# A change to a kernel

A Trainium2 kernel in Tile for eight cores. Each change is traced through the code before it is run; then its result is given, and at the end why.

## The inputs

From the reference program:

~~~python
D_MODEL = 1024
BATCH = 1
SEQ = 2048
DEPTH = 1
CHUNK = 64
A_HEADS = 4
A_HEAD_DIM = 64
A_WIDTH = A_HEADS * A_HEAD_DIM
SGU_BLOCK = 128
B_WIDTH = 256
CONV_WIDTH = 31
C_HEADS = 8
C_HEAD_DIM = 64
C_WIDTH = C_HEADS * C_HEAD_DIM
DECAY_LORA = 64
ICLR_LORA = 64
MIX_WIDTH = A_WIDTH + B_WIDTH + C_WIDTH
PLE_DIM = 256
C_SHIFT_COLS = 3 * C_WIDTH + DECAY_LORA + ICLR_LORA
IN_COLS = 3 * A_WIDTH + 3 * B_WIDTH + C_SHIFT_COLS + C_WIDTH
RMS_EPS = 1e-6
LN_EPS = 1e-5
GN_EPS = 64e-5
DECAY_SCALE = math.exp(-0.5)
kernel_name = "hybrid_sgu_conformer_rwkv7_stream"
_drawn_inputs = setup_float32
def setup_float32(seed: int = 0) -> dict:
    key = jax.random.key(0)
    ks = jax.random.split(key, 40)
    f32 = jnp.float32
    def nrm(k, shape, scale):
        return jax.random.normal(k, shape, f32) * scale
    def gain(k, shape):
        return 1.0 + 0.05 * jax.random.normal(k, shape, f32)
    L = DEPTH
    return {
        'x': nrm(ks[0], (BATCH, SEQ, D_MODEL), 1.0),
        'p': nrm(ks[1], (DEPTH, BATCH, SEQ, PLE_DIM), 1.0),
        'pre_norm_g': gain(ks[2], (L, D_MODEL)),
        'w_in': nrm(ks[3], (L, D_MODEL, IN_COLS), D_MODEL ** -0.5),
        'sgu_ln_g': gain(ks[4], (L, A_WIDTH)),
        'sgu_ln_b': nrm(ks[5], (L, A_WIDTH), 0.01),
        'sgu_w': nrm(ks[6], (L, A_HEADS, SGU_BLOCK, SGU_BLOCK), SGU_BLOCK ** -0.5),
        'sgu_b': 1.0 + nrm(ks[7], (L, A_HEADS, SGU_BLOCK), 0.1),
        'conv_w': nrm(ks[8], (L, CONV_WIDTH, B_WIDTH), CONV_WIDTH ** -0.5),
        'conv_b': nrm(ks[9], (L, B_WIDTH), 0.01),
        'conv_ln_g': gain(ks[10], (L, B_WIDTH)),
        'conv_ln_b': nrm(ks[11], (L, B_WIDTH), 0.01),
        'pw_w': nrm(ks[12], (L, B_WIDTH, B_WIDTH), B_WIDTH ** -0.5),
        'pw_b': nrm(ks[13], (L, B_WIDTH), 0.01),
        'shift_mu': jax.random.uniform(ks[14], (L, C_SHIFT_COLS), f32),
        'w0': nrm(ks[15], (L, C_WIDTH), 0.5),
        'w_up': nrm(ks[16], (L, DECAY_LORA, C_WIDTH), 0.5 * DECAY_LORA ** -0.5),
        'a0': nrm(ks[17], (L, C_WIDTH), 0.5),
        'a_up': nrm(ks[18], (L, ICLR_LORA, C_WIDTH), 0.5 * ICLR_LORA ** -0.5),
        'k_k': 0.85 + nrm(ks[19], (L, C_WIDTH), 0.05),
        'k_a': gain(ks[20], (L, C_WIDTH)),
        'r_k': nrm(ks[21], (L, C_HEADS, C_HEAD_DIM), 0.1),
        'lnx_g': gain(ks[22], (L, C_WIDTH)),
        'lnx_b': nrm(ks[23], (L, C_WIDTH), 0.01),
        'w_out': nrm(ks[24], (L, MIX_WIDTH, D_MODEL), MIX_WIDTH ** -0.5),
        'post_norm_g': gain(ks[25], (L, D_MODEL)),
        'ple_w': nrm(ks[26], (L, PLE_DIM, D_MODEL), PLE_DIM ** -0.5),
        'ple_gate_w': nrm(ks[27], (L, D_MODEL, D_MODEL), D_MODEL ** -0.5),
        'ple_gate_b': nrm(ks[28], (L, D_MODEL), 0.01),
    }
def setup_float32(seed=0):
    import zlib
    import numpy as np
    out = dict(_drawn_inputs(seed))
    spreads = {}
    factors = {'sgu_ln_g': 4.287,
     'sgu_ln_b': 46.773,
     'conv_b': 8.0,
     'conv_ln_g': 4.609,
     'conv_ln_b': 59.558,
     'pw_b': 40.9,
     'k_k': 64.0,
     'lnx_b': 30.131,
     'ple_gate_b': 43.271,
     'sgu_b': 4.385,
     'w_up': 4.712,
     'k_a': 5.031,
     'lnx_g': 6.005}
    for name, (base, spread) in spreads.items():
        noise = np.random.default_rng([zlib.crc32(name.encode()), seed]).standard_normal(out[name].shape)
        drawn = base * np.exp(spread * noise) if base else spread * noise
        out[name] = __import__('jax').numpy.asarray(drawn.astype(out[name].dtype))
    for name, factor in factors.items():
        out[name] = (out[name] * factor).astype(out[name].dtype)
    return out
def setup_inputs():
    return {k: jnp.asarray(v).astype(jnp.bfloat16) for k, v in setup_float32(0).items()}
~~~

## The kernel

This version passes the check below. Parts that the changes do not touch are left out, as marked.

~~~python
import math
import numpy as np
import ml_dtypes
from concourse import mybir, bass
from concourse.libnrt import get_dma_mask_from_physical, logical_to_physical_core_id, PhysicalAddress
BF = mybir.dt.bfloat16
F32 = mybir.dt.float32
I32 = mybir.dt.int32
A = mybir.ActivationFunctionType
OP = mybir.AluOpType
DS = math.exp(-0.5)
def input_shard_spec():
    return {}
def consts():
    p = np.arange(128)
    c = np.zeros((128, 1664), np.float32)
    c[:, 0:128] = np.eye(128)
    s = (p % 64)[:, None]
    t = np.arange(64)[None, :]
    lt = (s < t).astype(np.float32)
    le = (s <= t).astype(np.float32)
    c[:, 128:192] = -0.5 * lt
# ... lines 23 to 39 left out
def kernel(tc, ins, outs):
    nc = tc.nc
    V, S, G, PE, SY = nc.vector, nc.scalar, nc.gpsimd, nc.tensor, nc.sync
    out = outs[0]
    pid = nc.partition_id()
    RG = [list(range(8))]
# ... lines 46 to 49 left out
    with tc.sbuf_pool(name="sb", bufs=1) as sb, tc.sbuf_pool(name="wk", bufs=2) as wk, \
            tc.sbuf_pool(name="big", bufs=1) as big, \
            tc.psum_pool(name="ps", bufs=4) as pp:
        def T(shape, dt, name):
            return sb.tile(shape, dt, name=name)
        def bank(dt=F32, tag="b"):
            n = 512 if dt == F32 else 1024
            return pp.tile([128, n], dt, name=tag)
        def fbank(dt=F32):
            return bank(dt, "f")
# ... lines 60 to 72 left out
        xh = front.tile([128, 256], BF, name="xh")
        x2 = ins["x"][0]
        mk = T([128, 1], F32, "mk")
        SY.dma_start(out=xh[:], in_=x2[bass.ds((pid * 256 + 2016) % 2048, 32), :].rearrange("t (q c) -> (t q) c", q=4))
        for tt in range(2):
            SY.dma_start(out=xt[:, tt, :], in_=x2[bass.ds(pid * 256 + tt * 128, 128), :])
        SY.dma_start(out=mk[:], in_=msk_d[bass.ds(pid, 1), :].rearrange("o p -> p o"))
        cs_ = T([128, 1664], BF, "cst")
        S.dma_start(out=cs_[:], in_=cst_d[:, :])
        idn = cs_[:, 0:128]
        id64 = cs_[:, 448:512]
        ones_r = cs_[0:1, 704:832]
        rows = {}
        pos = {0: 0, 1: 0, 2: 0}
        def vec(which, q, name, ap, n):
            rows[name] = (which, pos[which])
            vr = (vrA, vrB, vrC)[which]
            q.dma_start(out=vr[pos[which]:pos[which] + n, :], in_=ap)
            pos[which] += n
        def r1(name):
            return ins[name][0].rearrange("(t p) -> t p", p=128)
        vec(0, S, "png", r1("pre_norm_g"), 8)
        vec(0, S, "mu", r1("shift_mu"), 13)
        vec(0, G, "kk", r1("k_k"), 4)
        vec(0, G, "a0", r1("a0"), 4)
        vec(0, G, "ka", r1("k_a"), 4)
        vec(1, G, "cw", ins["conv_w"][0].rearrange("w (t p) -> (w t) p", p=128), 62)
        vec(2, G, "rk", ins["r_k"][0].rearrange("(t h) d -> t (h d)", h=2), 4)
        vec(2, G, "lg", r1("lnx_g"), 4)
        vec(2, G, "lb", r1("lnx_b"), 4)
        vec(2, G, "pwb", r1("pw_b"), 2)
        vec(2, G, "clg", r1("conv_ln_g"), 2)
        vec(2, G, "clb", r1("conv_ln_b"), 2)
        win = ins["w_in"][0].rearrange("(k p) c -> p k c", p=128)
        def wload(name, c0, n, off):
            t = big.tile([128, 8, n], BF, name=name, offset=off * 1024)
            SY.dma_start(out=t[:], in_=win[:, :, c0:c0 + n])
            return t
        wkk = wload("wkk", 2048, 512, 2)
        wl = wload("wl", 3072, 128, 0)
        wup = T([128, 512], BF, "wup")
        SY.dma_start(out=wup[0:64, :], in_=ins["w_up"][0])
        SY.dma_start(out=wup[64:128, :], in_=ins["a_up"][0])
        w0r = T([1, 512], BF, "w0r")
        SY.dma_start(out=w0r[:], in_=ins["w0"][:, :])
        wr = wload("wr", 1536, 512, 10)
        wv = wload("wv", 2560, 512, 18)
        wB = wload("wB", 768, 768, 26)
        sgw = T([128, 4, 128], BF, "sgw")
        SY.dma_start(out=sgw[:], in_=ins["sgu_w"][0].rearrange("h i j -> i h j"))
        sgub = T([1, 512], BF, "sgub")
        SY.dma_start(out=sgub[:], in_=ins["sgu_b"][:, :, :].rearrange("o h i -> o (h i)"))
        convb = T([1, 256], BF, "convb")
        SY.dma_start(out=convb[:], in_=ins["conv_b"][:, :])
        lgB = T([128, 256], BF, "lgB")
        SY.dma_start(out=lgB[:], in_=ins["sgu_ln_g"][0].partition_broadcast(128))
        lbB = T([128, 256], BF, "lbB")
        SY.dma_start(out=lbB[:], in_=ins["sgu_ln_b"][0].partition_broadcast(128))
        wA = wload("wA", 0, 768, 38)
        wg = wload("wg", 3200, 512, 50)
        pww = T([128, 2, 256], BF, "pww")
        SY.dma_start(out=pww[:], in_=ins["pw_w"][0].rearrange("(k p) c -> p k c", p=128))
        pt = T([128, 2, 256], BF, "pt")
        SY.dma_start(out=pt[:], in_=ins["p"][0, 0][bass.ds(pid * 256, 256), :].rearrange("(t p) c -> p t c", p=128))
        wple = T([128, 2, 1024], BF, "wple")
        SY.dma_start(out=wple[:], in_=ins["ple_w"][0].rearrange("(k p) c -> p k c", p=128))
        gateb = T([1, 1024], BF, "gateb")
        SY.dma_start(out=gateb[:], in_=ins["ple_gate_b"][:, :])
        pgB = T([128, 1024], BF, "pgB")
        SY.dma_start(out=pgB[:], in_=ins["post_norm_g"][0].partition_broadcast(128))
        mhalf = T([128, 4], F32, "mhalf")
        V.memset(mhalf[:], -0.5)
        def rsqrt_pool(y, u, n):
            G.tensor_tensor(y, u, mhalf[0:u.shape[0], 0:n], OP.pow)
        def rsqrt(u, shape, name):
            sh = list(shape)
            ti = wk.tile(sh, I32, name=name + "_i")
            y = wk.tile(sh, F32, name=name + "_y")
            a = wk.tile(sh, F32, name=name + "_a")
            full = tuple(slice(None) for _ in sh)
            V.tensor_scalar(ti[full], u.bitcast(I32), 1, None, OP.logical_shift_right)
            V.tensor_scalar(y[full].bitcast(I32), ti[full], -1.0, 1597463007.0, OP.mult, OP.add)
            for _ in range(2):
                V.tensor_tensor(a[full], y[full], y[full], OP.mult)
                V.scalar_tensor_tensor(a[full], a[full], -0.5, u, OP.mult, OP.mult)
                V.scalar_tensor_tensor(y[full], a[full], 1.5, y[full], OP.add, OP.mult)
            return y
        class Fill:
            def __init__(self):
                self.q = []
                self.side = None
            def drain_side(self):
                for _ in self.side:
                    pass
            def add(self, *g):
                self.q.extend(g)
            def go(self, n=1):
                while n > 0 and self.q:
                    if self.side is not None:
                        next(self.side, None)
                    try:
                        n -= next(self.q[0]) or 1.0
                    except StopIteration:
                        self.q.pop(0)
            def flush(self):
                self.go(10 ** 6)
        fill = Fill()
        P = T([128, 4, 4, 66], BF, "P")
        V.memset(P[:, :, :, 0:1], 1.0)
        vtA = T([128, 128], F32, "vtA")
        vtB = T([128, 128], F32, "vtB")
        vtC = T([128, 128], F32, "vtC")
        pvt = bank(BF)
        PE.transpose(pvt[:, 0:128], vrA[:], idn)
        V.tensor_copy(vtA[:], pvt[:, 0:128])
        def col(name, i=0):
            w, c = rows[name]
            return (vtA, vtB, vtC)[w][:, c + i:c + i + 1]
        def colr(name, n):
            w, c = rows[name]
            return (vtA, vtB, vtC)[w][:, c:c + n]
        dv = T([128, 64], F32, "dv")
        doff = {}
        dpos = [0]
        def derive(name, src, n, m, a):
            doff[name] = dpos[0]
            V.tensor_scalar(dv[:, dpos[0]:dpos[0] + n], colr(src, n), m, a, OP.mult, OP.add)
            dpos[0] += n
        def dcol(name, i=0):
            return dv[:, doff[name] + i:doff[name] + i + 1]
# ... lines 203 to 207 left out
        blk4 = front.tile([128, 128], F32, name="blk4")
        V.tensor_copy(blk4[:], cs_[:, 1088:1216])
        junk = front.tile([128, 1024], BF, name="junk")
        junk2 = front.tile([128, 1024], BF, name="junk2")
# ... lines 212 to 220 left out
        rs = T([128, 3], F32, "rs")
        V.tensor_scalar(ms[:, 2:3], pss[:, 0:1], 1.0 / 1024, 1e-6, OP.mult, OP.add)
        V.tensor_scalar(ms[:, 0:2], ss[:, 0:2], 1.0 / 1024, 1e-6, OP.mult, OP.add)
        rsqrt_pool(rs[:], ms[:], 3)
        BD = T([128, 4, 4, 128], BF, "BD")
# ... lines 226 to 229 left out
        xs = front.tile([128, 2, 1024], BF, name="xs")
        xhs = front.tile([128, 256], BF, name="xhs")
# ... lines 232 to 255 left out
        def zT(dst, wt, c0, lo, n):
            for k in range(8):
                PE.matmul(dst, lhsT=wt[:, k, c0:c0 + 128], rhs=hT[:, k, lo:lo + n], start=(k == 0), stop=(k == 7))
        def shifted(dst, wt, c0, mi):
            ps = bank()
            zT(ps[:, 0:257], wt, c0, 31, 257)
            tmp = wk.tile([128, 256], BF, name="shtmp")
            S.activation(tmp[:], ps[:, 0:256], A.Identity, scale=col("mu", mi))
            V.scalar_tensor_tensor(dst, ps[:, 1:257], dcol("omu", mi), tmp[:], OP.mult, OP.add)
        def shifted_ag(dst, wt, c0, mi):
            ps = bank()
            zT(ps[:, 0:257], wt, c0, 31, 257)
            tmp = wk.tile([128, 256], BF, name="shtmp")
            tmq = wk.tile([128, 256], BF, name="shtmq")
            S.activation(tmp[:], ps[:, 0:256], A.Identity, scale=col("mu", mi))
            S.activation(tmq[:], ps[:, 1:257], A.Identity, scale=dcol("omu", mi))
            G.tensor_tensor(dst, tmp[:], tmq[:], OP.add)
        def H(h):
            return slice(h * 64, h * 64 + 64)
        y2 = T([128, 2, 286], BF, "y2")
        cn = T([128, 2, 256], BF, "cn")
        OUT = T([128, 8, 256], BF, "OUT")
        s2 = T([128, 2, 256], BF, "s2")
        vn = T([128, 2, 256], BF, "vn")
        WT = T([128, 4, 128], BF, "WT")
        G1 = T([128, 4, 256], BF, "G1")
        G2 = T([128, 4, 256], BF, "G2")
        pT = T([128, 2, 256], BF, "pT")
        late_t = {}
        vT = T([128, 4, 256], BF, "vT")
        rkp = T([128, 4, 256], BF, "rkp")
        rkm = T([128, 4, 128], BF, "rkm")
        diag = big.tile([128, 2, 31, 128], BF, name="diag", offset=58 * 1024)
        def g_vecs():
            pv2 = fbank(BF)
            PE.transpose(pv2[:, 0:128], vrC[:], idn)
            V.tensor_copy(vtC[:], pv2[:, 0:128])
            derive("lbh", "lb", 4, 0.5, 0.0)
            derive("clgh", "clg", 2, 0.5, 0.0)
            derive("clbh", "clb", 2, 0.5, 0.0)
            for ct in range(4):
                G.tensor_scalar(rkm[:, ct, :], cs_[:, 512:640], col("rk", ct), 0.5, OP.mult, OP.mult)
        def g_diag():
            for ct in range(2):
                for w in range(31):
                    G.tensor_scalar(diag[:, ct, w, :], idn, col("cw", w * 2 + ct), 0.5, OP.mult, OP.mult)
                    if w % 3 == 2:
                        yield
        def ln_tok(dst, src):
            st = wk.tile([128, 6], F32, name="bst")
            mv = wk.tile([128, 2], F32, name="bmv")
            V.bn_stats(st[:], src)
            V.bn_aggr(mv[:], st[:])
            ve = wk.tile([128, 1], F32, name="bve")
            V.tensor_scalar(ve[:], mv[:, 1:2], 1e-5, None, OP.add)
            rr = wk.tile([128, 1], F32, name="brr")
            rsqrt_pool(rr[:], ve[:], 1)
            V.tensor_scalar(dst, src, mv[:, 0:1], rr[:, 0:1], OP.subtract, OP.mult)
        sgb = T([128, 512], BF, "sgb")
        def g_Bz():
            for ct in range(2):
                pv_, pg_ = fbank(), fbank()
                zT(pg_[:, 0:286], wB, 256 + ct * 128, 2, 286)
                yield
                zT(pv_[:, 0:286], wB, ct * 128, 2, 286)
                yield
                th = wk.tile([128, 286], BF, name="th286")
                S.activation(th[:], pg_[:, 0:286], A.Tanh, scale=0.5)
                V.scalar_tensor_tensor(y2[:, ct, :], th[:], 1.0, pv_[:, 0:286], OP.add, OP.mult)
            pgb = fbank()
            for ct in range(2):
                zT(pgb[:, ct * 256:(ct + 1) * 256], wB, 512 + ct * 128, 32, 256)
                yield
            th = wk.tile([128, 512], BF, name="th512")
            S.activation(th[:], pgb[:], A.Tanh, scale=0.5)
            V.scalar_tensor_tensor(sgb[:], th[:], 1.0, pgb[:], OP.add, OP.mult)
        def g_conv():
            fill.drain_side()
            for tt in range(2):
                pc = fbank()
                PE.matmul(pc[:, 0:256], lhsT=ones_r, rhs=convb[:], start=True, stop=False)
                for ct in range(2):
                    for w in range(31):
                        PE.matmul(pc[:, ct * 128:(ct + 1) * 128], lhsT=y2[:, ct, tt * 128 + w:tt * 128 + w + 128],
                                  rhs=diag[:, ct, w, :], start=False, stop=(w == 30 and ct == 1))
                        if w in (9, 20, 30):
                            yield 0.7
                ln_tok(cn[:, tt, :], pc[:, 0:256])
            pb = fbank(BF)
            pcn = pb[:, 0:512].rearrange("p (a t) -> p a t", a=2)
            for ct in range(2):
                for tt in range(2):
                    PE.transpose(pcn[:, ct, tt * 128:(tt + 1) * 128], cn[:, tt, ct * 128:(ct + 1) * 128], idn)
            yield 0.3
            for ct in range(2):
                th = wk.tile([128, 256], BF, name="th256")
                hv = wk.tile([128, 256], BF, name="hv256")
                S.activation(th[:], pcn[:, ct, :], A.Tanh, scale=dcol("clgh", ct), bias=dcol("clbh", ct))
                V.tensor_scalar(hv[:], pcn[:, ct, :], col("clg", ct), col("clb", ct), OP.mult, OP.add)
                V.scalar_tensor_tensor(s2[:, ct, :], th[:], 1.0, hv[:], OP.add, OP.mult)
            yield 0.6
            ppw = fbank()
            for co in range(2):
                for ci in range(2):
                    PE.matmul(ppw[:, co * 256:(co + 1) * 256], lhsT=pww[:, ci, co * 128:(co + 1) * 128], rhs=s2[:, ci, :],
                              start=(ci == 0), stop=(ci == 1))
            yield 0.5
            for ct in range(2):
                tb = wk.tile([128, 256], BF, name="tb256")
                S.activation(tb[:], ppw[:, ct * 256:(ct + 1) * 256], A.Identity, scale=0.5, bias=col("pwb", ct))
                V.scalar_tensor_tensor(OUT[:, 2 + ct, :], tb[:], 0.5, sgb[:, ct * 256:(ct + 1) * 256], OP.mult, OP.mult)
        def g_A():
            pvs = [fbank() for _ in range(2)]
            for tt in range(2):
                for k in range(8):
                    PE.matmul(pvs[tt][:, 0:256], lhsT=hT[:, k, 32 + tt * 128:160 + tt * 128], rhs=wA[:, k, 256:512],
                              start=(k == 0), stop=(k == 7))
                yield
            for tt in range(2):
                ln_tok(vn[:, tt, :], pvs[tt][:, 0:256])
                G.tensor_tensor(vn[:, tt, :], vn[:, tt, :], lgB[:], OP.mult)
                G.tensor_tensor(vn[:, tt, :], vn[:, tt, :], lbB[:], OP.add)
            pb = fbank(BF)
            for h in range(4):
                PE.transpose(pb[:, h * 128:(h + 1) * 128], sgw[:, h, :], idn)
            S.activation(WT[:], pb[:, 0:512].rearrange("p (a t) -> p a t", a=4), A.Copy)
            V.memset(WT[64:128, :, 0:64], 0.0)
            yield 0.3
            pu, pga = fbank(), fbank()
            for ct in range(2):
                zT(pga[:, ct * 256:(ct + 1) * 256], wA, 512 + ct * 128, 32, 256)
                yield
            th = wk.tile([128, 512], BF, name="th512")
            S.activation(th[:], pga[:], A.Tanh, scale=0.5)
            sga = wk.tile([128, 512], BF, name="sg512")
            V.scalar_tensor_tensor(sga[:], th[:], 1.0, pga[:], OP.add, OP.mult)
            for ct in range(2):
                zT(pu[:, ct * 256:(ct + 1) * 256], wA, ct * 128, 32, 256)
                yield
            us = wk.tile([128, 512], BF, name="us512")
            V.scalar_tensor_tensor(us[:], pu[:], 0.5, sga[:], OP.mult, OP.mult)
            pmx = fbank()
            for h in range(4):
                for tt in range(2):
                    o = pmx[H(h % 2), (h // 2) * 256 + tt * 128:(h // 2) * 256 + tt * 128 + 128]
                    PE.matmul(o, lhsT=vn[:, tt, h * 64:(h + 1) * 64], rhs=WT[:, h, :], start=True, stop=False)
                    PE.matmul(o, lhsT=ones_r[:, 0:64], rhs=sgub[:, h * 128:(h + 1) * 128], start=False, stop=True)
            yield
            V.tensor_tensor(OUT[:, 0:2, :].rearrange("p a t -> p (a t)"), pmx[:], us[:], OP.mult)
        def g_gc():
            for g2 in range(2):
                pz, pbn = fbank(), fbank()
                for j in range(2):
                    ct = g2 * 2 + j
                    zT(pz[:, j * 256:(j + 1) * 256], wg, ct * 128, 32, 256)
                    PE.matmul(pbn[:, j * 256:(j + 1) * 256], lhsT=rkm[:, ct, :], rhs=rkp[:, ct, :], start=True, stop=True)
                    yield
                th = wk.tile([128, 512], BF, name="th512")
                S.activation(th[:], pz[:], A.Tanh, scale=0.5)
                sgc = wk.tile([128, 512], BF, name="sg512")
                V.scalar_tensor_tensor(sgc[:], th[:], 1.0, pz[:], OP.add, OP.mult)
                bv = wk.tile([128, 512], BF, name="bv512")
                V.tensor_tensor(bv[:], pbn[:], vT[:, g2 * 2:g2 * 2 + 2, :].rearrange("p a t -> p (a t)"), OP.mult)
                for j in range(2):
                    ct = g2 * 2 + j
                    G.tensor_scalar(G1[:, ct, :], sgc[:, j * 256:(j + 1) * 256], col("lg", ct), 0.5, OP.mult, OP.mult)
                    V.scalar_tensor_tensor(G2[:, ct, :], bv[:, j * 256:(j + 1) * 256], dcol("lbh", ct),
                                           sgc[:, j * 256:(j + 1) * 256], OP.add, OP.mult)
        def g_ple():
            ple = late_t["ple"] = big.tile([128, 2, 1024], BF, name="ple", offset=44 * 1024)
            pb = fbank(BF)
            for k in range(2):
                for tt in range(2):
                    PE.transpose(pb[:, k * 256 + tt * 128:k * 256 + tt * 128 + 128], pt[:, tt, k * 128:(k + 1) * 128], idn)
            S.activation(pT[:], pb[:, 0:512].rearrange("p (a t) -> p a t", a=2), A.Copy, scale=0.5)
            yield 0.3
            for tt in range(2):
                for n in range(2):
                    pl = fbank()
                    for k in range(2):
                        PE.matmul(pl[:], lhsT=pT[:, k, tt * 128:(tt + 1) * 128], rhs=wple[:, k, n * 512:(n + 1) * 512],
                                  start=(k == 0), stop=(k == 1))
                    S.activation(ple[:, tt, n * 512:(n + 1) * 512], pl[:], A.Copy)
                    yield 0.5
        lo_ = T([128, 256], BF, "lora")
        thw = front.tile([128, 2, 512], BF, name="thw")
        PL = T([128, 4, 4], F32, "PL")
        tha = front.tile([128, 4, 256], BF, name="tha")
        iP = front.tile([128, 4, 4, 64], BF, name="iP")
        kT = front.tile([128, 4, 256], BF, name="kT")
        rT = front.tile([128, 4, 256], BF, name="rT")
        sq = front.tile([128, 4, 256], BF, name="sq")
        rie = front.tile([128, 16, 64], BF, name="rie")
        kk = front.tile([128, 4, 256], BF, name="kkn")
        bb = front.tile([128, 4, 256], BF, name="bb")
        mm = front.tile([128, 4, 256], BF, name="mm")
        kp = front.tile([128, 4, 256], BF, name="kp")
        AR = T([128, 4, 4, 2, 64], BF, "AR")
        bh = T([128, 4, 256], BF, "bh")
        kh = T([128, 4, 256], BF, "kh")
        def c4(ap):
            return ap.rearrange("p (c t) -> p c t", c=4)
        for ct in range(4):
            shifted(kT[:, ct, :], wkk, ct * 128, 4 + ct)
            S.activation(sq[:, ct, :], kT[:, ct, :], A.Square, scale=col("kk", ct))
        fill.side = g_diag()
        for _ in range(11):
            next(fill.side)
        shifted(lo_[:], wl, 0, 12)
        S.activation(lo_[0:64, :], lo_[0:64, :], A.Tanh)
# ... lines 466 to 493 left out
            for j in range(2):
                ct = g2 * 2 + j
                for tt in range(2):
                    o = pc_[:, j * 256 + tt * 128:j * 256 + (tt + 1) * 128]
                    PE.matmul(o, lhsT=thw[:, tt, ct * 128:(ct + 1) * 128], rhs=cs_[:, 960:1088], start=True, stop=False)
                    PE.matmul(o, lhsT=ones_r, rhs=cs_[0:1, 1216:1344], start=False, stop=True)
            cv = pc_[:].rearrange("p (j c t) -> p j c t", j=2, c=4)
            gs = slice(g2 * 2, g2 * 2 + 2)
            S.activation(P[:, gs, :, 1:65], cv, A.Exp, scale=-0.5 * DS)
            S.activation(iP[:, gs], cv, A.Exp, scale=0.5 * DS)
            S.activation(PL[:, gs], cv[:, :, :, 63], A.Exp, scale=-0.5 * DS)
        shifted(rT[:, 3, :], wr, 384, 3)
        fill.add(g_Bz(), g_A(), g_conv(), g_gc(), g_ple())
        for ct in range(4):
            G.tensor_scalar(mm[:, ct, :], tha[:, ct, :], dcol("kah", ct), dcol("omka", ct), OP.mult, OP.add)
            G.tensor_tensor(kp[:, ct, :], kT[:, ct, :], mm[:, ct, :], OP.mult)
        for ct in range(4):
            G.tensor_tensor(rkp[:, ct, :], rT[:, ct, :], kp[:, ct, :], OP.mult)
        for ct in range(4):
            pr = bank()
            for tt in range(2):
                PE.matmul(pr[:, tt * 128:(tt + 1) * 128],
                          lhsT=rie[:, tt * 8 + ct * 2:tt * 8 + ct * 2 + 2, :].rearrange("p h d -> p (h d)"), rhs=idn,
                          start=True, stop=True)
            V.scalar_tensor_tensor(kk[:, ct, :], kT[:, ct, :], col("kk", ct), pr[:, 0:256], OP.mult, OP.mult)
            V.scalar_tensor_tensor(bb[:, ct, :], tha[:, ct, :], 1.0, kk[:, ct, :], OP.add, OP.mult)
            V.tensor_tensor(AR[:, ct, :, 0, :], c4(kk[:, ct, :]), P[:, ct, :, 0:64], OP.mult)
            V.tensor_tensor(AR[:, ct, :, 1, :], c4(rT[:, ct, :]), P[:, ct, :, 1:65], OP.mult)
            V.tensor_tensor(c4(bh[:, ct, :]), c4(bb[:, ct, :]), iP[:, ct], OP.mult)
            V.tensor_tensor(c4(kh[:, ct, :]), c4(kp[:, ct, :]), iP[:, ct], OP.mult)
            shifted_ag(vT[:, ct, :], wv, ct * 128, 8 + ct)
        g_vecs()
        front_cm.__exit__(None, None, None)
        fill.go(2)
        mid_cm = tc.sbuf_pool(name="mid", bufs=1, reuse_waits="tile")
        mid = mid_cm.__enter__()
        EV = big.tile([128, 8, 4, 128], BF, name="EV", offset=2 * 1024)
        wo = big.tile([128, 8, 1024], BF, name="wo", offset=10 * 1024)
        SY.dma_start(out=wo[:], in_=ins["w_out"][0].rearrange("(k p) c -> p k c", p=128))
        coll = tc.collective(replica_groups=RG, shared_outs=[EV[:]], sems=1)
        cc = coll.__enter__()
        units = [(ct, hh, cp, q) for ct in range(4) for hh in range(2) for cp in range(2) for q in range(2)]
        def sx(t, u):
            ct, hh, cp, q = u
            return t[H(q), hh, ct * 2 + cp, :]
        def sy(t, u):
            ct, hh, cp, q = u
            return t[H(hh), q, ct * 2 + cp, :]
        def ml_bank(kind, hh, cpair, src):
            pm = bank()
            pmv = pm[:].rearrange("p (b a t) -> p b a t", b=2, a=2)
            for j in range(2):
                ct = cpair * 2 + j
                for c in range(4):
                    PE.matmul(pmv[H(c % 2), j, c // 2, :], lhsT=src[H(hh), ct, c * 64:(c + 1) * 64],
                              rhs=AR[H(hh), ct, c, :, :].rearrange("p a t -> p (a t)"), start=True, stop=True)
            dst = ML[:, cpair * 2:cpair * 2 + 2, hh, :, kind, :]
            m = cs_[:, 128 + kind * 128:256 + kind * 128].unsqueeze(1).unsqueeze(1).to_broadcast([128, 2, 2, 128])
            if kind == 0:
                V.tensor_tensor(dst, pmv, m, OP.mult)
            else:
                S.activation(dst, pmv, A.Copy)
                for j in range(2):
                    d1 = ML[:, cpair * 2 + j, hh, :, 1, :]
                    G.tensor_tensor(d1, d1, cs_[:, 256:384].unsqueeze(1).to_broadcast([128, 2, 128]), OP.mult)
        X = [mid.tile([128, 4, 256], BF, name="X%d" % c) for c in range(4)]
        WU = mid.tile([128, 8, 2, 2, 64], BF, name="WU")
        QT = mid.tile([128, 4, 2, 2, 64], BF, name="QT")
        Vk, Bk, Kk = [mid.tile([128, 2, 4, 128], BF, name=n_) for n_ in ("Vk", "Bk", "Kk")]
        ML = mid.tile([128, 4, 2, 2, 2, 128], BF, name="ML")
        for cpair in range(2):
            for hh in range(2):
                ml_bank(0, hh, cpair, bh)
            fill.go(1)
        chunk_cm = tc.sbuf_pool(name="chunk", bufs=2, reuse_waits="tile")
        chunk = chunk_cm.__enter__()
        NX = chunk.tile([128, 2, 8, 64], BF, name="NX", bufs=1)
        for hh in range(2):
            pm = bank()
            pmv = pm[:].rearrange("p (a t) -> p a t", a=8)
            for ct in range(4):
                for c in range(4):
                    q, cp = c % 2, c // 2
                    PE.matmul(pmv[H(q), ct * 2 + cp, :], lhsT=AR[H(hh), ct, c, 0, :], rhs=bh[H(hh), ct, c * 64:(c + 1) * 64],
                              start=True, stop=True)
            V.tensor_tensor(NX[:, hh], pmv, cs_[:, 384:448].unsqueeze(1).to_broadcast([128, 8, 64]), OP.mult)
        def ml(u, kind, m):
            ct, hh, cp, q = u
            return ML[H(q), ct, hh, cp, kind, m * 64:(m + 1) * 64]
        cpy_i = [0]
        def evac(dst, src):
            cpy_i[0] += 1
            if cpy_i[0] % 3 == 0:
                V.tensor_copy(dst, src)
            else:
                S.activation(dst, src, A.Copy)
        def stage(name, terms, src, stay=False):
            dst = chunk.tile([128, 2, 8, 64], BF, name=name)
            to = src if stay else ("Y" if src == "X" else "X")
            if not stay:
                pb = [bank() for _ in range(2)]
                for u in units:
                    ct, hh, cp, q = u
                    sh, dh = (q, hh) if src == "X" else (hh, q)
                    o = pb[sh][:].rearrange("p (a t) -> p a t", a=8)[H(dh), ct * 2 + cp, :]
                    tl = terms(u)
                    for i, (l, r) in enumerate(tl):
                        PE.matmul(o, lhsT=l, rhs=r, start=(i == 0), stop=(i == len(tl) - 1))
                for b in range(2):
                    evac(dst[:, b], pb[b][:].rearrange("p (a t) -> p a t", a=8))
            else:
                for sh in range(2):
                    for other in range(2):
                        pb1 = bank()
                        pv = pb1[:].rearrange("p (a t) -> p a t", a=8)
                        for u in units:
                            ct, hh, cp, q = u
                            h_, o_ = (q, hh) if src == "X" else (hh, q)
                            if h_ != sh or o_ != other:
                                continue
                            tl = terms(u)
                            for i, (l, r) in enumerate(tl):
                                PE.matmul(pv[H(sh), ct * 2 + cp, :], lhsT=l, rhs=r, start=(i == 0), stop=(i == len(tl) - 1))
                        evac(dst[H(sh), other], pv[H(sh)])
            fill.go(1.5 if src == 'X' else 1)
            return dst
        def half_of(u, lay):
            return u[3] if lay == "X" else u[1]
        fill.go(1)
        for cpair in range(2):
            for hh in range(2):
                ml_bank(1, hh, cpair, kh)
        A_ = lambda u: sx(NX, u)
        AT_ = lambda u: ml(u, 0, 0)
        TT = stage("TT", lambda u: [(A_(u), id64[H(u[3])]), (id64[H(u[3])], id64[H(u[3])])], "X")
        lay = "X"
        A2 = stage("Aq", lambda u: [(AT_(u), A_(u))], "X")
        AT2 = stage("ATq", lambda u: [(A_(u), AT_(u))], "X")
        lay = "Y"
        for m in (2, 4, 8, 16, 32):
            g = sx if lay == "X" else sy
            last = m == 32
            TTn = stage("TT", lambda u: [(g(A2, u), g(TT, u)), (id64[H(half_of(u, lay))], g(TT, u))], lay, stay=last)
            A2n = AT2n = None
            if m < 32:
                A2n = stage("Aq", lambda u: [(g(AT2, u), g(A2, u))], lay)
            if m < 16:
                AT2n = stage("ATq", lambda u: [(g(A2, u), g(AT2, u))], lay)
            TT, A2, AT2 = TTn, A2n, AT2n
            if not last:
                lay = "X" if lay == "Y" else "Y"
        assert lay == "Y"
        def tok_layout(src, dst, rhs, scale):
            for cp in range(2):
                pb = bank()
                pv = pb[:].rearrange("p (b c) -> p b c", b=4)
                for ct in range(4):
                    PE.matmul(pv[:, ct, :], lhsT=src[:, ct, cp * 128:(cp + 1) * 128], rhs=rhs, start=True, stop=True)
                if scale == 1.0:
                    evac(dst[:, cp], pv)
                else:
                    S.activation(dst[:, cp], pv, A.Copy, scale=scale)
        tok_layout(vT, Vk, cs_[:, 832:960], 1.0)
        fill.go(1)
        tok_layout(bh, Bk, idn, 0.5)
        tok_layout(kh, Kk, idn, 1.0)
        fill.go(1)
        def tk(t, u):
            ct, hh, cp, q = u
            return t[H(q), cp, ct, hh * 64:hh * 64 + 64]
        RH = chunk.tile([128, 2, 8, 128], BF, name="RH", bufs=1)
        for hh in range(2):
            pa = bank(BF)
            pv = pa[:].rearrange("p (q a t) -> p q a t", q=2, a=8)
            for ct in range(4):
                for c in range(4):
                    PE.transpose(pv[H(hh), c % 2, ct * 2 + c // 2, :], AR[H(hh), ct, c, 0, :], id64[H(hh)])
            S.activation(RH[H(hh), :, :, 0:64], pv[H(hh)], A.Copy, scale=-1.0)
        pls = [bank() for _ in range(2)]
        for u in units:
            ct, hh, cp, q = u
            o = pls[q][:].rearrange("p (a t) -> p a t", a=8)[H(hh), ct * 2 + cp, :]
            PE.matmul(o, lhsT=ml(u, 1, 0), rhs=tk(Vk, u), start=True, stop=True)
        for q in range(2):
            evac(RH[:, q, :, 64:128], pls[q][:].rearrange("p (a t) -> p a t", a=8))
        fill.go(2)
        for hh in range(2):
            for g4 in range(2):
                pb = bank()
                pv = pb[:].rearrange("p (a t) -> p a t", a=4)
                for s4 in range(4):
                    sl = g4 * 4 + s4
                    for q in range(2):
                        PE.matmul(pv[H(q), s4, :], lhsT=TT[H(hh), q, sl, :], rhs=RH[H(hh), q, sl, :], start=True, stop=True)
                evac(WU[:, g4 * 4:g4 * 4 + 4, :, hh, :], pv.rearrange("p a (j t) -> p a j t", j=2))
        def wu(u, j):
            ct, hh, cp, q = u
            return WU[H(q), ct * 2 + cp, j, hh, :]
# ... lines 692 to 694 left out
        SS = late.tile([128, 8, 4, 64], BF, name="SS")
        V.memset(SS[:, 0], 0.0)
        fill.go(1)
        ARv = AR[:].rearrange("p ct (cp q) two t -> p ct cp q two t", q=2)
        blkm = cs_[:, 512:640].unsqueeze(1).to_broadcast([128, 4, 128])
        def wu2(ct, c, j):
            return WU[H(c % 2), ct * 2 + c // 2, j].rearrange("p h t -> p (h t)")
        def maps(c):
            q, cp = c % 2, c // 2
            pg = bank()
            ph_ = bank()
            for ct in range(4):
                o = pg[:, ct * 128:(ct + 1) * 128]
                PE.matmul(o, lhsT=wu2(ct, c, 0), rhs=Bk[H(q), cp, ct, :], start=True, stop=False)
                for hh in range(2):
                    e_ = cs_[H(q), 1536 - hh * 64:1664 - hh * 64]
                    PE.matmul(o, lhsT=e_, rhs=e_, start=False, stop=(hh == 1))
            for ct in range(4):
                o = ph_[:, ct * 128:(ct + 1) * 128]
                PE.matmul(o, lhsT=Bk[H(q), cp, ct, :], rhs=wu2(ct, c, 1), start=True, stop=False)
                PE.matmul(o, lhsT=Kk[H(q), cp, ct, :], rhs=Vk[H(q), cp, ct, :], start=False, stop=True)
            V.tensor_tensor(BD[:, c], pg[:].rearrange("p (a t) -> p a t", a=4), blkm, OP.mult)
            for hh in range(2):
                S.activation(Hs[H(hh), c, :, H(hh)], ph_[:].rearrange("p (a t) -> p a t", a=4)[H(hh), :, H(hh)], A.Copy)
        def chain(c):
            for g2 in range(2):
                pb = bank()
                for j in range(2):
                    ct = g2 * 2 + j
                    o = pb[:, j * 256:(j + 1) * 256]
                    if c == 0:
                        PE.matmul(o[:, 0:128], lhsT=BD[:, c, ct, :], rhs=idn, start=True, stop=True)
                        PE.matmul(o[:, 128:256], lhsT=idn, rhs=Hs[:, c, ct, :], start=True, stop=True)
                    else:
                        PE.matmul(o, lhsT=BD[:, c, ct, :], rhs=X[c - 1][:, ct, :], start=True, stop=False)
                        PE.matmul(o[:, 128:256], lhsT=idn, rhs=Hs[:, c, ct, :], start=False, stop=True)
                if g2 == 0:
                    V.tensor_tensor(X[c][:, 0:2, :], pb[:].rearrange("p (a t) -> p a t", a=2),
                                    PL[:, 0:2, c:c + 1].to_broadcast([128, 2, 256]), OP.mult)
                else:
                    for j in range(2):
                        S.activation(X[c][:, 2 + j, :], pb[:, j * 256:(j + 1) * 256], A.Copy, scale=PL[:, 2 + j, c:c + 1])
        maps(0)
        maps(1)
        fill.go(1)
        chain(0)
        maps(2)
        fill.go(1)
        chain(1)
        maps(3)
        fill.go(1)
        chain(2)
        fill.go(2)
        chain(3)
        fill.go(2)
        SD = late.tile([128, 4, 128], BF, name="SD")
        pb = bank(BF)
        pv = pb[:, 0:512].rearrange("p (a t) -> p a t", a=4)
        for ct in range(4):
            PE.transpose(pv[:, ct, :], X[3][:, ct, 0:128], idn)
        for hh in range(2):
            S.activation(SD[H(hh), :, 0:64], pv[H(hh), :, hh * 64:hh * 64 + 64], A.Copy)
            V.tensor_copy(SD[H(hh), :, 64:128], X[3][H(hh), :, 128 + hh * 64:192 + hh * 64])
        (sem,) = cc.sems
        n_ = cc.remote_dma_broadcast_einops(EV[:].rearrange("p r a b -> p r (a b)"), SD[:].rearrange("p a b -> p (a b)"),
                                            remote_sem=sem, repeat="R p f -> S p R f")
        cc.wait_inc(sem, n_, acquire=[EV[:]])
        coll.__exit__(None, None, None)
        for q in range(2):
            pq = bank()
            v8 = pq[:].rearrange("p (a t) -> p a t", a=8)
            for u in units:
                if u[3] != q:
                    continue
                ct, hh, cp, _ = u
                PE.matmul(v8[H(hh), ct * 2 + cp, :], lhsT=wu(u, 0), rhs=ml(u, 0, 1), start=True, stop=True)
            V.tensor_tensor(QT[:, :, :, q, :], pq[:].rearrange("p (ct cp t) -> p ct cp t", ct=4, cp=2),
                            ARv[:, :, :, q, 1, :], OP.add)
        Qp = late.tile([128, 4, 2, 2, 64], BF, name="Qp")
        V.tensor_copy(Qp[:, :, 0, 0, :], QT[:, :, 0, 0, :])
# ... lines 775 to 780 left out
        Y0 = [bank() for _ in range(2)]
        for q in range(2):
            yv = Y0[q][:].rearrange("p (a t) -> p a t", a=8)
            for u in units:
                if u[3] != q:
                    continue
                ct, hh, cp, _ = u
                PE.matmul(yv[H(hh), ct * 2 + cp, :], lhsT=wu(u, 1), rhs=ml(u, 0, 1), start=True, stop=False)
                PE.matmul(yv[H(hh), ct * 2 + cp, :], lhsT=tk(Vk, u), rhs=ml(u, 1, 1), start=False, stop=True)
        Yc = late.tile([128, 4, 2, 2, 64], BF, name="Yc")
        for q in range(2):
            S.activation(Yc[:, :, :, q, :], Y0[q][:].rearrange("p (ct cp t) -> p ct cp t", ct=4, cp=2), A.Copy)
        fill.flush()
        wga = big.tile([128, 8, 1024], BF, name="wga", offset=26 * 1024)
        SY.dma_start(out=wga[:], in_=ins["ple_gate_w"][0].rearrange("(k p) c -> p k c", p=128))
        yb = [bank() for _ in range(2)]
        for g2 in range(2):
            for j in range(2):
                ct = g2 * 2 + j
                PE.matmul(yb[g2][:, j * 256:(j + 1) * 256], lhsT=idn, rhs=Yc[:, ct].rearrange("p a b t -> p (a b t)"), start=(j == 0), stop=False)
                for c in range(1, 4):
                    q, cp = c % 2, c // 2
                    PE.matmul(yb[g2][:, j * 256 + c * 64:j * 256 + (c + 1) * 64], lhsT=X[c - 1][:, ct, 128:256], rhs=QT[:, ct, cp, q, :],
                              start=False, stop=False)
        V.tensor_copy(SS[:, 1], EV[:, 0, :, 64:128])
        for j in range(1, 7):
            for hh in range(2):
                pb = bank()
                pv = pb[:, 0:256].rearrange("p (a t) -> p a t", a=4)
                PE.matmul(pv[H(hh)], lhsT=id64[H(hh)], rhs=EV[H(hh), j, :, 64:128], start=True, stop=False)
                for ct in range(4):
                    PE.matmul(pv[H(hh), ct, :], lhsT=EV[H(hh), j, ct, 0:64], rhs=SS[H(hh), j, ct, :], start=False, stop=(ct == 3))
                if hh == 0:
                    V.tensor_copy(SS[H(hh), j + 1], pv[H(hh)])
                else:
                    S.activation(SS[H(hh), j + 1], pv[H(hh)], A.Copy)
        for hh in range(2):
            V.tensor_copy(Sbd[H(hh), :, hh * 64:hh * 64 + 64], SS[H(hh), bass.ds(pid, 1), :, :].rearrange("p o a t -> p (o a) t"))
        ple = late_t["ple"]
        yg = big.tile([128, 4, 256], BF, name="yg", offset=42 * 1024)
        sqy = late.tile([128, 4, 256], BF, name="sqy")
        for g2 in range(2):
            for j in range(2):
                ct = g2 * 2 + j
                PE.matmul(yb[g2][:, j * 256:(j + 1) * 256], lhsT=Sbd[:, ct, :], rhs=Qp[:, ct].rearrange("p a b t -> p (a b t)"), start=False, stop=(j == 1))
            gsl = slice(g2 * 2, g2 * 2 + 2)
            yv2 = yb[g2][:].rearrange("p (a t) -> p a t", a=2)
            S.activation(sqy[:, gsl], yv2, A.Square)
            V.tensor_tensor(yg[:, gsl], yv2, G1[:, gsl], OP.mult)
        pst = bank()
        for tt in range(2):
# ... lines 832 to 834 left out
        va = wk.tile([128, 16], F32, name="gva")
        V.tensor_scalar(va[:], pst[:, 0:16], 64e-5, None, OP.add)
        gr = rsqrt(va[:], [128, 16], "ri")
        def fin(shape, name, off):
            return big.tile(shape, BF, name=name, offset=int(off * 1024))
# ... lines 840 to 846 left out
        EO = [eo.tile([128, 8, 512], BF, name="EO%d" % i) for i in range(4)]
# ... lines 848 to 857 left out
        for tt in range(2):
            tsl = slice(tt * 128, (tt + 1) * 128)
            pr_ = bank()
            for ct in range(4):
                PE.matmul(pr_[:, ct * 128:(ct + 1) * 128], lhsT=gre[:, tt * 8 + ct * 2:tt * 8 + ct * 2 + 2, :].rearrange("p a b -> p (a b)"),
                          rhs=idn, start=True, stop=True)
            t1 = fin([128, 4, 128], "gt1%d" % tt, tt)
            V.tensor_tensor(t1[:], pr_[:].rearrange("p (a t) -> p a t", a=4), yg[:, :, tsl], OP.mult)
            V.tensor_tensor(OUT[:, 4:8, tsl], t1[:], G2[:, :, tsl], OP.add)
            for n in range(2):
                pm = pmix[tt, n]
                for k in range(4, 8):
                    PE.matmul(pm[:], lhsT=OUT[:, k, tsl], rhs=wo[:, k, n * 512:(n + 1) * 512], start=False, stop=(k == 7))
                jk = wk.tile([128, 512], BF, name="th512")
                S.activation(jk[:], pm[:], A.Square, accum_out=sm[:, tt * 2 + n:tt * 2 + n + 1])
        for tt in range(2):
            tsl = slice(tt * 128, (tt + 1) * 128)
            x1 = fin([128, 1024], "x1_%d" % tt, 58 + 2 * tt)
            sv = wk.tile([128, 1], F32, name="sv")
            V.tensor_tensor(sv[:], sm[:, tt * 2:tt * 2 + 1], sm[:, tt * 2 + 1:tt * 2 + 2], OP.add)
            V.tensor_scalar(sv[:], sv[:], 1.0 / 1024, 1e-6, OP.mult, OP.add)
            pr2 = wk.tile([128, 1], F32, name="pr2")
            rsqrt_pool(pr2[:], sv[:], 1)
            px = bank(BF)
            x1T = fin([128, 8, 128], "x1T_%d" % tt, 62 + 2 * tt)
            for n in range(2):
                ns = slice(n * 512, (n + 1) * 512)
                V.scalar_tensor_tensor(x1[:, ns], pmix[tt, n][:], pr2[:, 0:1], pgB[:, ns], OP.mult, OP.mult)
                V.tensor_tensor(x1[:, ns], x1[:, ns], xt[:, tt, ns], OP.add)
                for k in range(n * 4, n * 4 + 4):
                    PE.transpose(px[:, k * 128:(k + 1) * 128], x1[:, k * 128:(k + 1) * 128], idn)
# ... lines 889 to 891 left out
            for n in range(2):
# ... lines 893 to 895 left out
                for k in range(8):
                    PE.matmul(pg2[:], lhsT=x1T[:, k, :], rhs=wga[:, k, ns], start=False, stop=(k == 7))
                th = wk.tile([128, 512], BF, name="th512")
                S.activation(th[:], pg2[:], A.Tanh, scale=0.5)
                t2 = wk.tile([128, 512], BF, name="us512")
                V.scalar_tensor_tensor(t2[:], th[:], 1.0, ple[:, tt, ns], OP.add, OP.mult)
                V.tensor_tensor(of[:, ns], t2[:], x1[:, ns], OP.add)
        (s0, s1, s2_, s3) = oc.sems
        sems = [s0, s1, s2_, s3]
        outv = out[0].rearrange("(r h p) c -> h p r c", h=2, p=128)
        for arm in tc.SwitchCoreId([mybir.EngineType.Pool, mybir.EngineType.SP], n=128):
# ... lines 907 to 909 left out
            if rank == 0:
# ... lines 911 to 914 left out
                for i in range(4):
                    tt, n = i // 2, i % 2
                    ns = slice(n * 512, (n + 1) * 512)
                    SY.dma_start(out=outv[tt][:, 0, ns], in_=ofs[tt][:, ns])
                    SY.dma_start(out=outv[tt][:, 1:8, ns], in_=EO[i][:, 1:8, :])
            else:
                mask = get_dma_mask_from_physical(int(arm), root.phys)
                for i in range(4):
# ... lines 923 to 929 left out
~~~

## The check

Each version is built for the chip and then run in the instruction-level simulator with its race detector on. The run must end, and the outputs must be finite and agree with the reference within bounds. A version can fail by a data race, a semaphore race, a deadlock, NaN or inf, wrong values, a read of memory that it has not written, or a refusal by the build. The simulator fills memory that was never written with NaN and refuses most reads of bytes that still belong to an earlier tile. Tile gives a tile its slot at its first write; tiles of one tag take their slots in the order in which the code first writes them, while other ready work may be reordered; a deadlock over slots is found when the kernel is built.

## Change 1, to the kernel above

~~~diff
--- before.py
+++ after.py
@@ -1,3 +1,4 @@
+import itertools
 import math
 import numpy as np
 import ml_dtypes
@@ -165,15 +166,17 @@
                 for _ in self.side:
                     pass
             def add(self, *g):
-                self.q.extend(g)
-            def go(self, n=1):
+                self.q.append(itertools.chain(*g))
+            def go(self, n=1.0):
                 while n > 0 and self.q:
                     if self.side is not None:
                         next(self.side, None)
+                    g = self.q.pop(0)
                     try:
-                        n -= next(self.q[0]) or 1.0
+                        n -= next(g) or 1.0
+                        self.q.append(g)
                     except StopIteration:
-                        self.q.pop(0)
+                        pass
             def flush(self):
                 self.go(10 ** 6)
         fill = Fill()
@@ -503,7 +506,10 @@
             S.activation(iP[:, gs], cv, A.Exp, scale=0.5 * DS)
             S.activation(PL[:, gs], cv[:, :, :, 63], A.Exp, scale=-0.5 * DS)
         shifted(rT[:, 3, :], wr, 384, 3)
-        fill.add(g_Bz(), g_A(), g_conv(), g_gc(), g_ple())
+        fill.add(g_Bz(), g_conv())
+        fill.add(g_A(), g_gc())
+        late_fill = Fill()
+        late_fill.add(g_ple())
         for ct in range(4):
             G.tensor_scalar(mm[:, ct, :], tha[:, ct, :], dcol("kah", ct), dcol("omka", ct), OP.mult, OP.add)
             G.tensor_tensor(kp[:, ct, :], kT[:, ct, :], mm[:, ct, :], OP.mult)
@@ -615,30 +621,28 @@
                             for i, (l, r) in enumerate(tl):
                                 PE.matmul(pv[H(sh), ct * 2 + cp, :], lhsT=l, rhs=r, start=(i == 0), stop=(i == len(tl) - 1))
                         evac(dst[H(sh), other], pv[H(sh)])
-            fill.go(1.5 if src == 'X' else 1)
             return dst
         def half_of(u, lay):
             return u[3] if lay == "X" else u[1]
-        fill.go(1)
+        A_ = lambda u: sx(NX, u)
+        AT_ = lambda u: ml(u, 0, 0)
+        A2 = stage("Aq", lambda u: [(AT_(u), A_(u))], "X")
+        AT2 = stage("ATq", lambda u: [(A_(u), AT_(u))], "X")
+        TT = stage("TT", lambda u: [(A_(u), id64[H(u[3])]), (id64[H(u[3])], id64[H(u[3])])], "X")
         for cpair in range(2):
             for hh in range(2):
                 ml_bank(1, hh, cpair, kh)
-        A_ = lambda u: sx(NX, u)
-        AT_ = lambda u: ml(u, 0, 0)
-        TT = stage("TT", lambda u: [(A_(u), id64[H(u[3])]), (id64[H(u[3])], id64[H(u[3])])], "X")
-        lay = "X"
-        A2 = stage("Aq", lambda u: [(AT_(u), A_(u))], "X")
-        AT2 = stage("ATq", lambda u: [(A_(u), AT_(u))], "X")
         lay = "Y"
         for m in (2, 4, 8, 16, 32):
             g = sx if lay == "X" else sy
             last = m == 32
-            TTn = stage("TT", lambda u: [(g(A2, u), g(TT, u)), (id64[H(half_of(u, lay))], g(TT, u))], lay, stay=last)
             A2n = AT2n = None
             if m < 32:
                 A2n = stage("Aq", lambda u: [(g(AT2, u), g(A2, u))], lay)
             if m < 16:
                 AT2n = stage("ATq", lambda u: [(g(A2, u), g(AT2, u))], lay)
+            TTn = stage("TT", lambda u: [(g(A2, u), g(TT, u)), (id64[H(half_of(u, lay))], g(TT, u))], lay, stay=last)
+            fill.go(0.7)
             TT, A2, AT2 = TTn, A2n, AT2n
             if not last:
                 lay = "X" if lay == "Y" else "Y"
@@ -736,17 +740,14 @@
                         S.activation(X[c][:, 2 + j, :], pb[:, j * 256:(j + 1) * 256], A.Copy, scale=PL[:, 2 + j, c:c + 1])
         maps(0)
         maps(1)
-        fill.go(1)
         chain(0)
         maps(2)
-        fill.go(1)
         chain(1)
         maps(3)
-        fill.go(1)
         chain(2)
-        fill.go(2)
+        fill.go(0.7)
         chain(3)
-        fill.go(2)
+        fill.go(0.7)
         SD = late.tile([128, 4, 128], BF, name="SD")
         pb = bank(BF)
         pv = pb[:, 0:512].rearrange("p (a t) -> p a t", a=4)
@@ -790,9 +791,6 @@
         Yc = late.tile([128, 4, 2, 2, 64], BF, name="Yc")
         for q in range(2):
             S.activation(Yc[:, :, :, q, :], Y0[q][:].rearrange("p (ct cp t) -> p ct cp t", ct=4, cp=2), A.Copy)
-        fill.flush()
-        wga = big.tile([128, 8, 1024], BF, name="wga", offset=26 * 1024)
-        SY.dma_start(out=wga[:], in_=ins["ple_gate_w"][0].rearrange("(k p) c -> p k c", p=128))
         yb = [bank() for _ in range(2)]
         for g2 in range(2):
             for j in range(2):
@@ -802,6 +800,7 @@
                     q, cp = c % 2, c // 2
                     PE.matmul(yb[g2][:, j * 256 + c * 64:j * 256 + (c + 1) * 64], lhsT=X[c - 1][:, ct, 128:256], rhs=QT[:, ct, cp, q, :],
                               start=False, stop=False)
+        fill.go(2)
         V.tensor_copy(SS[:, 1], EV[:, 0, :, 64:128])
         for j in range(1, 7):
             for hh in range(2):
@@ -814,9 +813,12 @@
                     V.tensor_copy(SS[H(hh), j + 1], pv[H(hh)])
                 else:
                     S.activation(SS[H(hh), j + 1], pv[H(hh)], A.Copy)
+            fill.go(0.7)
         for hh in range(2):
             V.tensor_copy(Sbd[H(hh), :, hh * 64:hh * 64 + 64], SS[H(hh), bass.ds(pid, 1), :, :].rearrange("p o a t -> p (o a) t"))
-        ple = late_t["ple"]
+        fill.flush()
+        wga = big.tile([128, 8, 1024], BF, name="wga", offset=26 * 1024)
+        SY.dma_start(out=wga[:], in_=ins["ple_gate_w"][0].rearrange("(k p) c -> p k c", p=128))
         yg = big.tile([128, 4, 256], BF, name="yg", offset=42 * 1024)
         sqy = late.tile([128, 4, 256], BF, name="sqy")
         for g2 in range(2):
@@ -870,6 +872,8 @@
                     PE.matmul(pm[:], lhsT=OUT[:, k, tsl], rhs=wo[:, k, n * 512:(n + 1) * 512], start=False, stop=(k == 7))
                 jk = wk.tile([128, 512], BF, name="th512")
                 S.activation(jk[:], pm[:], A.Square, accum_out=sm[:, tt * 2 + n:tt * 2 + n + 1])
+        late_fill.flush()
+        ple = late_t["ple"]
         for tt in range(2):
             tsl = slice(tt * 128, (tt + 1) * 128)
             x1 = fin([128, 1024], "x1_%d" % tt, 58 + 2 * tt)
~~~

### Trace

**Step 1. The hunks in order.**
- `import itertools`: host only.
- `Fill.add` appends one `itertools.chain(*g)`, and `go` pops the head, steps it and re-appends it. This alters issue order on PSUM tag "f" and on the `wk` tags.
- `fill.add(g_Bz(), g_conv())`, `fill.add(g_A(), g_gc())`, `late_fill.add(g_ple())`: two rotating chains, and a second Fill.
- `stage` loses its `fill.go`. `Aq` and `ATq` are built before `TT`, `ml_bank(1, ...)` comes after them, the loop order becomes Aq, ATq, TT, and `fill.go(0.7)` is added. Tags Aq, ATq, TT and "b" are touched.
- The `fill.go` calls around `maps`/`chain` are thinned.
- `fill.flush()` and the `wga` load (big, 26 KiB offset) move behind the `Sbd` copies, and `fill.go` is added around the state loop.
- `ple = late_t["ple"]` moves behind `late_fill.flush()`, which follows the loop of `pmix` matmuls.

**Step 2. Does the new `go` end and keep every generator?** One trip is `g = self.q.pop(0)`, `n -= next(g) or 1.0`, `self.q.append(g)`. On StopIteration the chain is exhausted and stays popped. A chain moves from `g_Bz` into `g_conv` inside one `next`, so nothing is skipped. `g_conv` calls `fill.drain_side()` from inside `go`, but that iterates `self.side`, which is not running then, because `next(self.side, None)` has already returned. `late_fill.side` is None, and `g_ple` never drains. With `n = 10 ** 6`, the few dozen yields end on an empty queue.

**Step 3. Does each generator still find its inputs?** `g_conv` reads `y2` and `sgb`, which come from `g_Bz`, ahead in the same chain; `diag` is completed by `drain_side` before its first matmul. `g_A` reads `hT`, `wA`, `sgw`, `lgB`, `lbB`. `g_gc` reads `rkm`, `rkp`, `vT`; `g_vecs()` and the `vT` loop precede the first `fill.go(2)`. No chain reads what the other writes: `OUT[:, 0:2]` comes from g_A and `OUT[:, 2+ct]` from g_conv. This closes.

**Step 4. Can tag "f" with four slots hold two interleaved chains?** By hand:
- `fill.go(2)`: Bz writes pg (1 live), A writes pvs[0] (2 live).
- `go(1)`, cpair 0: Bz writes pv (3). `go(1)`, cpair 1: A writes pvs[1] (4).
- m=2: Bz resumes. Its Tanh `S.activation` is the last read of pg and its `scalar_tensor_tensor(y2...)` the last read of pv, and both stand before `zT(pg_...)` of ct=1. Live: 2, then 3.
- m=4: A runs `ln_tok` on both pvs, which frees them, then writes `pb`, copies it to WT, and yields 0.3. n is 0.4, so Bz writes its second pv. Live: 2.
- m=8: A writes pga (3). m=16: Bz frees two and writes pgb (2). m=32: A finishes pga.

Later, `g_conv` holds at most one across a yield (pc, then pb, then ppw), `g_A` one (pu or pmx), and `g_gc` two (pz, pbn). The maximum is four, and a fifth is never first-written before the reads that free one, which stand earlier in the code. Four slots suffice.

**Step 5. The `wk` tags, two slots each.** `th512`, `bst`, `bmv`, `bve`, `brr` and `th286` are written and last read inside one step. `sga` ("sg512") lives across two yields and `us512` across one, both only in chain 2. `sgc` shares "sg512" but follows g_A in that chain. None needs a third slot.

**Step 6. Does the reordered squaring read a replaced tile?** m=2: A2 is Aq#1, AT2 is ATq#1, TT is TT#1. `A2n` writes Aq#2 from `g(AT2,u), g(A2,u)`; `AT2n` writes ATq#2; TTn reads Aq#1 and TT#1 while both Aq slots are live. The names are rebound only at `TT, A2, AT2 = TTn, A2n, AT2n`, and the lambdas are called inside `stage`, so they bind to old values. m=4: Aq#3 needs Aq#1 free, and its last reader, TTn of m=2, is already in the code. m=16 makes Aq but no ATq. m=32 makes neither, and TTn reads the Aq of m=16. Operands and layouts equal the earlier order: the first three stages use literal "X", then `lay = "Y"` is set before the loop and before `half_of` is used with it.

**Step 7. `ml_bank(1, ...)` after the stages.** It fills `ML[..., 1, :]`. The stages read `ml(u, 0, 0)` only; the first kind-1 reader is `ml(u, 1, 0)` into `pls`, later. Closed.

**Step 8. The state loop and flush.** Tag "b" holds two `yb` accumulators plus a rotating `pb`, as the code already had. The inserted fill uses tag "f", other banks, so no start flag there can clear bits of `yb`: by the Trainium skill, a first-matmul clear covers only the output's own 2 KiB bank. `G1` is first read by `yg`'s product after the flush. `wga` covers 26 to 42 KiB, over wB (26–38) and wA (38–50), and is loaded after their last readers in the code.

**Step 9. `ple`'s place.** It is 4096 B at 44 KiB, 44–48, inside old wA. `yg` is 42–44 and `wga` ends at 42; x1 starts at 58. No printed tile overlaps. `late_t["ple"]` is set when g_ple starts, which `late_fill.flush()` does before the moved read. The printed use is `ple[:, tt, ns]` in the last loop.

**Step 10. Can `late_fill.flush()` starve for an "f" bank while all four `pmix` are live?** The allocation of pmix is left out. The worst case is all four in "f". Then `pb` of g_ple must wait for `pmix[0,0]`, whose last read, `x1[:, ns]`, stands later in the code. Is there a cycle? That read needs `sm`, filled by the Square activations issued before the flush, then `sv` on Vector, `rsqrt_pool` on GpSimd and the product on Vector. None of these reads `ple`, and g_ple puts work only on TensorE and ScalarE. So the Vector read proceeds even if TensorE stands at the transpose.

**Step 11. The rest of that chain.** After x1 for tt=0, pmix[0,0] and pmix[0,1] are free. pb takes one and pl#1 the other; pl#2 takes pb's after the pT copy, and pl#3 and pl#4 follow as the `ple` copies free theirs. The `ple` that `t2` of tt=0 reads comes from pl#1 and pl#2, and pl#3 and pl#4 reuse banks that the `ple` copies free, so pmix[1,*] need not be free first. Every wait points to work that does not depend on the waiter. If some pmix are in "b", more "f" slots are free.

**Step 12. Weighing.** No fault stands. The riskiest access is `pb` of g_ple at the late flush; what closes it is `V.scalar_tensor_tensor(x1[:, ns], pmix[tt, n][:], pr2[:, 0:1], ...)`, which frees a bank without needing `ple`. The residual risk lies in the left-out `pmix` and `pg2` lines. The forecast is a pass.

Verdict before the run: it passes the check (chance of passing: 84 in 100).

### Result

The version passed the check.

## Why change 1 passed

A near version read memory that it had not written, or went out of bounds:

~~~text
concourse.bass_interp.WorkerFailure: Worker process crashed during simulation: 1 (exit code 1), 2 (exit code 1), 3 (exit code 1), 4 (exit code 1), 5 (exit code 1), 6 (exit code 1), 7 (exit code 1), 8 (exit code 1)
Worker 1 raised RuntimeError: Attempt to read data for sbuf tensor ML_666 (id: 113) accessed memory that's potentially conflicting with
- sq_285 (line 450, id: 72)
(The other workers' errors are in this exception's `raised`, and on stderr.)
~~~

From that version to this one:

~~~diff
--- before.py
+++ after.py
@@ -630,5 +630,7 @@
         AT2 = stage("ATq", lambda u: [(A_(u), AT_(u))], "X")
         TT = stage("TT", lambda u: [(A_(u), id64[H(u[3])]), (id64[H(u[3])], id64[H(u[3])])], "X")
-        fill.go(0.7)
+        for cpair in range(2):
+            for hh in range(2):
+                ml_bank(1, hh, cpair, kh)
         lay = "Y"
         for m in (2, 4, 8, 16, 32):
~~~

The easiest break lies in the regrouped squaring. `ML` holds two kinds. Kind 0 is written before the stages. Kind 1 gets its bytes only from `ml_bank(1, hh, cpair, kh)`, which the change moves from before the stages to after the third.

The stages read `ml(u, 0, 0)`, so they do not need kind 1. The first reader outside `ml_bank` is `lhsT=ml(u, 1, 0)` into `pls`; `ml(u, 1, 1)` follows for `Y0`. The kept loop stands before both: four calls over `cpair` and `hh`, each covering two `ct` and both `c % 2` halves, write the whole kind-1 part.

The near version has `fill.go(0.7)` where this loop stands, and no other printed call writes kind 1. `ML` is a `mid` tile, opened after `front_cm.__exit__`, and `sq` is a `front` tile. The message names exactly this pair: a read of `ML_666` on bytes still of `sq_285`. The blamed read is likely the `pls` matmul; the message does not name the instruction.

The deciding rule comes from the checker as stated and from the message: bytes never rewritten still belong to the earlier tile. Apart from the near version's extra `fill.go(0.7)` and the kernel before the change, no run with another fill placement is shown.

On a chip. No chip run of this version is shown, and a pass in the simulator leaves that open.

The trace in hindsight. Step 7 decided it: it placed the moved call before `ml(u, 1, 0)`, which is the dependency the near version lost. One phrase there is false: "the first kind-1 reader is `ml(u, 1, 0)`". The first is the in-place `G.tensor_tensor(d1, d1, ...)` inside `ml_bank`, after the `S.activation` that fills `d1`; the closure stands.

Recounts agree for step 4 (at most four live "f" banks), step 6 (`Aq`, `ATq`, `TT` within two slots) and step 9 (4096 B at 44 KiB).

Steps 10 and 11 rest on the left-out `pmix` allocation, and step 9 partly on left-out `fin` tiles. The pass settles for the checker that neither fails; it does not show which tag `pmix` uses.

To carry over. When a producer call is moved among stages of a kernel whose pools reuse memory, list which part of the tile each call writes and find that call again before that part's first outside reader.
